# Splitting the postponed scatter of the first expert pair into two halves, one per token tile, run at pairs 4 and 11 through banks 0 and 1

A Trainium2 kernel in raw Bass, reviewed for correctness before it was run.

## The reference

~~~python
import math
import jax
import jax.numpy as jnp
from jax import lax
import numpy as np
D_MODEL = 2048
BATCH = 1
SEQ = 256
DEPTH = 1
CHUNK = 64
N_META = 16
CONV_WIDTH = D_MODEL // 2
CONV_GROUPS = 8
CONV_KERNEL = 31
HEAD_DIM = 128
N_DELTA_HEADS = (D_MODEL // 2) // HEAD_DIM
DELTA_WIDTH = N_DELTA_HEADS * HEAD_DIM
SHORT_CONV = 4
MIX_WIDTH = CONV_WIDTH + DELTA_WIDTH
N_GROUPS = 4
EXPERTS_PER_GROUP = 8
N_EXPERTS = N_GROUPS * EXPERTS_PER_GROUP
TOP_K = 2
D_EXPERT = 512
EPS = 1e-6
IN_COLS = 2 * CONV_WIDTH + 4 * DELTA_WIDTH + 2 * N_DELTA_HEADS
kernel_name = 'hybrid_conformer_deltanet_hmoe'
def rmsnorm(x, g):
    xf = x.astype(jnp.float32)
    y = xf * lax.rsqrt(jnp.mean(xf * xf, axis=-1, keepdims=True) + EPS)
    return (y * g.astype(jnp.float32)).astype(x.dtype)
def causal_depthwise_conv(x, w):
    k = w.shape[0]
    xp = jnp.pad(x, ((0, 0), (k - 1, 0), (0, 0)))
    return lax.conv_general_dilated(
        xp, w[:, None, :].astype(x.dtype), window_strides=(1,), padding='VALID',
        dimension_numbers=('NWC', 'WIO', 'NWC'), feature_group_count=x.shape[-1])
def split_in_proj(p):
    c, dl, h = CONV_WIDTH, DELTA_WIDTH, N_DELTA_HEADS
    idx = [c, 2 * c, 2 * c + 3 * dl, 2 * c + 4 * dl, 2 * c + 4 * dl + h]
    return jnp.split(p, idx, axis=-1)
def conformer_conv(glu_a, glu_b, w_dw, b_dw, ln_g, ln_b):
    y = glu_a * jax.nn.sigmoid(glu_b)
    y = causal_depthwise_conv(y, w_dw) + b_dw.astype(y.dtype)
    b_, l_, _ = y.shape
    yg = y.reshape(b_, l_, CONV_GROUPS, CONV_WIDTH // CONV_GROUPS).astype(jnp.float32)
    mu = jnp.mean(yg, axis=-1, keepdims=True)
    var = jnp.mean(jnp.square(yg - mu), axis=-1, keepdims=True)
    yg = (yg - mu) * lax.rsqrt(var + EPS)
    y = yg.reshape(b_, l_, CONV_WIDTH) * ln_g.astype(jnp.float32) + ln_b.astype(jnp.float32)
    return jax.nn.silu(y).astype(glu_a.dtype)
def chunk_gated_delta_rule(q, k, v, beta, g):
    b_, l_, h_, d_ = q.shape
    pad = (-l_) % CHUNK
    def prep(t):
        t = jnp.pad(t, ((0, 0), (pad, 0)) + ((0, 0),) * (t.ndim - 2))
        t = t.reshape((b_, -1, CHUNK) + t.shape[2:])
        return jnp.moveaxis(t, 3, 2)
    q, k, v, beta, g = prep(q), prep(k), prep(v), prep(beta), prep(g)
    gc = jnp.cumsum(g, axis=-1)
    incl = jnp.tril(jnp.ones((CHUNK, CHUNK), dtype=bool))
    strict = jnp.tril(jnp.ones((CHUNK, CHUNK), dtype=bool), -1)
    decay = jnp.exp(jnp.where(incl, gc[..., :, None] - gc[..., None, :], -jnp.inf))
    kb = k * beta[..., None]
    vb = v * beta[..., None]
    m = jnp.einsum('bnhid,bnhjd->bnhij', kb, k) * decay
    a_mat = jnp.where(strict, m, 0.0) + jnp.eye(CHUNK, dtype=jnp.float32)
    rhs = jnp.concatenate([vb, kb * jnp.exp(gc)[..., None]], axis=-1)
    sol = lax.linalg.triangular_solve(a_mat, rhs, left_side=True, lower=True, unit_diagonal=True)
    u, w = sol[..., :d_], sol[..., d_:]
    intra = jnp.einsum('bnhid,bnhjd->bnhij', q, k) * decay
    q_dec = q * jnp.exp(gc)[..., None]
    k_dec = k * jnp.exp(gc[..., -1:] - gc)[..., None]
    g_last = jnp.exp(gc[..., -1])
    xs = tuple(jnp.moveaxis(t, 1, 0) for t in (u, w, q_dec, k_dec, intra, g_last))
    def step(s, inp):
        u_c, w_c, qd_c, kd_c, intra_c, gl_c = inp
        v_new = u_c - jnp.einsum('bhcd,bhde->bhce', w_c, s)
        o_c = jnp.einsum('bhcd,bhde->bhce', qd_c, s) + jnp.einsum('bhij,bhje->bhie', intra_c, v_new)
        s = s * gl_c[..., None, None] + jnp.einsum('bhcd,bhce->bhde', kd_c, v_new)
        return s, o_c
    s0 = jnp.zeros((b_, h_, d_, d_), jnp.float32)
    _, o = lax.scan(step, s0, xs)
    o = jnp.transpose(o, (1, 0, 3, 2, 4)).reshape(b_, -1, h_, d_)
    return o[:, pad:]
def gated_deltanet(qkv, z, beta_logit, decay_logit, sc_w, a_log, dt_bias, norm_g):
    b_, l_, _ = qkv.shape
    qkv = jax.nn.silu(causal_depthwise_conv(qkv, sc_w))
    q, k, v = (t.reshape(b_, l_, N_DELTA_HEADS, HEAD_DIM).astype(jnp.float32)
               for t in jnp.split(qkv, 3, axis=-1))
    q = q * lax.rsqrt(jnp.sum(q * q, axis=-1, keepdims=True) + EPS) * (HEAD_DIM ** -0.5)
    k = k * lax.rsqrt(jnp.sum(k * k, axis=-1, keepdims=True) + EPS)
    beta = jax.nn.sigmoid(beta_logit.astype(jnp.float32))
    g = -jnp.exp(a_log.astype(jnp.float32)) * jax.nn.softplus(
        decay_logit.astype(jnp.float32) + dt_bias.astype(jnp.float32))
    o = chunk_gated_delta_rule(q, k, v, beta, g)
    o = o * lax.rsqrt(jnp.mean(o * o, axis=-1, keepdims=True) + EPS) * norm_g.astype(jnp.float32)
    o = o * jax.nn.silu(z.reshape(b_, l_, N_DELTA_HEADS, HEAD_DIM).astype(jnp.float32))
    return o.reshape(b_, l_, DELTA_WIDTH).astype(z.dtype)
def hier_moe(u, w_group, b_group, w_router, b_router, w_gate, w_up, w_down):
    b_, l_, d_ = u.shape
    t = u.reshape(-1, d_)
    glog = (t @ w_group).astype(jnp.float32) + b_group.astype(jnp.float32)
    gprob = jax.nn.softmax(glog, axis=-1)
    gsel = jnp.argmax(glog, axis=-1)
    p_group = jnp.take_along_axis(gprob, gsel[:, None], axis=-1)
    elog = ((t @ w_router).astype(jnp.float32) + b_router.astype(jnp.float32)).reshape(
        -1, N_GROUPS, EXPERTS_PER_GROUP)
    elog_sel = jnp.take_along_axis(elog, gsel[:, None, None], axis=1)[:, 0]
    top_v, top_i = lax.top_k(elog_sel, TOP_K)
    w_k = jax.nn.softmax(top_v, axis=-1) * p_group
    within = jnp.sum(jax.nn.one_hot(top_i, EXPERTS_PER_GROUP, dtype=jnp.float32) * w_k[..., None], axis=1)
    comb = jax.nn.one_hot(gsel, N_GROUPS, dtype=jnp.float32)[:, :, None] * within[:, None, :]
    comb = comb.reshape(-1, N_EXPERTS).astype(t.dtype)
    out = jnp.zeros_like(t)
    for gi in range(N_GROUPS):
        sl = slice(gi * EXPERTS_PER_GROUP, (gi + 1) * EXPERTS_PER_GROUP)
        hg = jnp.einsum('nd,edf->nef', t, w_gate[sl])
        hu = jnp.einsum('nd,edf->nef', t, w_up[sl])
        hid = jax.nn.silu(hg) * hu * comb[:, sl, None]
        out = out + jnp.einsum('nef,efd->nd', hid, w_down[sl])
    return out.reshape(b_, l_, d_)
def setup_inputs(seed: int = 0) -> dict:
    key = jax.random.key(seed)
    ks = jax.random.split(key, 24)
    f32 = jnp.float32
    def nrm(k, shape, scale):
        return jax.random.normal(k, shape, f32) * scale
    dt = jnp.exp(jax.random.uniform(ks[9], (DEPTH, N_DELTA_HEADS), f32, math.log(1e-3), math.log(1e-1)))
    return {
        'x': nrm(ks[0], (BATCH, SEQ, D_MODEL), 1.0),
        'meta': nrm(ks[1], (N_META, D_MODEL), 1.0),
        'attn_norm': 1.0 + nrm(ks[2], (DEPTH, D_MODEL), 0.02),
        'w_in': nrm(ks[3], (DEPTH, D_MODEL, IN_COLS), D_MODEL ** -0.5),
        'conv_dw_w': nrm(ks[4], (DEPTH, CONV_KERNEL, CONV_WIDTH), CONV_KERNEL ** -0.5),
        'conv_dw_b': nrm(ks[5], (DEPTH, CONV_WIDTH), 0.02),
        'conv_ln_g': 1.0 + nrm(ks[6], (DEPTH, CONV_WIDTH), 0.02),
        'conv_ln_b': nrm(ks[7], (DEPTH, CONV_WIDTH), 0.02),
        'short_conv_w': nrm(ks[8], (DEPTH, SHORT_CONV, 3 * DELTA_WIDTH), SHORT_CONV ** -0.5),
        'a_log': jnp.log(jax.random.uniform(ks[10], (DEPTH, N_DELTA_HEADS), f32, 1.0, 16.0)),
        'dt_bias': dt + jnp.log(-jnp.expm1(-dt)),
        'delta_norm_g': 1.0 + nrm(ks[11], (DEPTH, HEAD_DIM), 0.02),
        'w_out': nrm(ks[12], (DEPTH, MIX_WIDTH, D_MODEL), MIX_WIDTH ** -0.5),
        'ffn_norm': 1.0 + nrm(ks[13], (DEPTH, D_MODEL), 0.02),
        'w_group': nrm(ks[14], (DEPTH, D_MODEL, N_GROUPS), D_MODEL ** -0.5),
        'b_group': nrm(ks[15], (DEPTH, N_GROUPS), 0.01),
        'w_router': nrm(ks[16], (DEPTH, D_MODEL, N_EXPERTS), D_MODEL ** -0.5),
        'b_router': nrm(ks[17], (DEPTH, N_EXPERTS), 0.01),
        'w_gate': nrm(ks[18], (DEPTH, N_EXPERTS, D_MODEL, D_EXPERT), D_MODEL ** -0.5),
        'w_up': nrm(ks[19], (DEPTH, N_EXPERTS, D_MODEL, D_EXPERT), D_MODEL ** -0.5),
        'w_down': nrm(ks[20], (DEPTH, N_EXPERTS, D_EXPERT, D_MODEL), D_EXPERT ** -0.5),
        'final_norm': 1.0 + nrm(ks[21], (D_MODEL,), 0.02),
    }
def reference(x, meta, attn_norm, w_in, conv_dw_w, conv_dw_b, conv_ln_g, conv_ln_b,
              short_conv_w, a_log, dt_bias, delta_norm_g, w_out, ffn_norm, w_group,
              b_group, w_router, b_router, w_gate, w_up, w_down, final_norm):
    b_ = x.shape[0]
    meta_b = jnp.broadcast_to(meta[None].astype(x.dtype), (b_, N_META, D_MODEL))
    h = jnp.concatenate([meta_b, x], axis=1)
    for l in range(DEPTH):
        u = rmsnorm(h, attn_norm[l])
        glu_a, glu_b, qkv, z, beta_logit, decay_logit = split_in_proj(u @ w_in[l])
        y_conv = conformer_conv(glu_a, glu_b, conv_dw_w[l], conv_dw_b[l], conv_ln_g[l], conv_ln_b[l])
        y_delta = gated_deltanet(qkv, z, beta_logit, decay_logit, short_conv_w[l],
                                 a_log[l], dt_bias[l], delta_norm_g[l])
        h = h + jnp.concatenate([y_conv, y_delta], axis=-1) @ w_out[l]
        u = rmsnorm(h, ffn_norm[l])
        h = h + hier_moe(u, w_group[l], b_group[l], w_router[l], b_router[l],
                         w_gate[l], w_up[l], w_down[l])
    return rmsnorm(h, final_norm)[:, N_META:]
_drawn_inputs = setup_inputs
def setup_inputs(seed=0):
    import zlib
    import numpy as np
    out = dict(_drawn_inputs(seed))
    spreads = {}
    factors = {'attn_norm': 3.403,
     'conv_ln_g': 12.531,
     'conv_ln_b': 24.536,
     'delta_norm_g': 3.714,
     'ffn_norm': 2.875,
     'b_group': 177.141,
     'b_router': 5.294,
     'final_norm': 21.144,
     'conv_dw_b': 3.368}
    for name, (base, spread) in spreads.items():
        noise = np.random.default_rng([zlib.crc32(name.encode()), seed]).standard_normal(out[name].shape)
        drawn = base * np.exp(spread * noise) if base else spread * noise
        out[name] = jnp.asarray(drawn.astype(out[name].dtype))
    for name, factor in factors.items():
        out[name] = (out[name] * factor).astype(out[name].dtype)
    return out
~~~

## The kernel before

This version passed the check below.

Parts that the change does not touch are left out, as marked.

~~~python
from contextlib import ExitStack
import concourse.bass as bass
import numpy as np
from concourse import mybir
F32 = mybir.dt.float32
I32 = mybir.dt.int32
U32 = mybir.dt.uint32
ALU = mybir.AluOpType
ACT = mybir.ActivationFunctionType
AX = mybir.AxisListType.X
P = 128
D = 2048
KD = D // P
META = 16
SEQ = 256
TT = SEQ // P
T = META + SEQ
HD = 128
NH = 8
CW = 1024
TAPS = 31
SHORT = 4
QKV = 3 * NH
NG = 4
EPG = 8
NE = NG * EPG
FE = 512
KF = FE // P
CAP = 64
EPS = 1e-6
NEG = 3e38
SLOTS = 12
SLOT = 2048
BIG = 4096
BANK = 512
PAIRS = NE // 2
AS_FREED = 16
POSTPONED_TO = 11
IN_HALVES = (1, 2, 3, 4, AS_FREED + 1)
HISTORY = TAPS - 1 - META
C_ID, C_UP, C_LOW, C_SUP, C_ONE, C_I64, C_I32, C_FOLD = 0, 128, 256, 384, 512, 640, 704, 736
C_FOLD4 = 736 + 36
C_HEAD = C_FOLD4 + 16
C_END = C_HEAD + 4
LEVELS = [1, 2, 4, 8, 16, 32, 64]
CHUNKS = [(0, META), (META, P), (META + P, P)]
PK = 4 * META
GROUPS = [(c, hh) for hh in range(2) for c in range(3)]
def shape_constants():
    i, j = np.arange(P)[:, None], np.arange(P)[None, :]
    cst = np.zeros((P, C_END), np.float32)
    cst[:, C_ID:C_ID + P] = i == j
    cst[:, C_UP:C_UP + P] = i <= j
    cst[:, C_LOW:C_LOW + P] = i > j
    cst[:, C_SUP:C_SUP + P] = i < j
    cst[:, C_ONE:C_ONE + P] = 1
    cst[:, C_I64:C_I64 + CAP] = np.arange(CAP)
    cst[:, C_I32:C_I32 + NE] = np.arange(NE)
    cst[:, C_FOLD:C_FOLD + 36] = i % CAP == np.arange(36)
    cst[:, C_FOLD4:C_FOLD4 + 16] = i % 32 == np.arange(16)
    cst[:, C_HEAD:C_HEAD + 4] = i // META == np.arange(4)
    masks = np.zeros((P, len(LEVELS), P), np.float32)
    for n, b in enumerate(LEVELS):
        masks[:, n] = (i // (2 * b) == j // (2 * b)) & (i // b % 2 == 1) & (j // b % 2 == 0)
# ... lines 65 to 87 left out
HALVES = (slice(0, CAP), slice(CAP, P))
A_BANKS, Y_BANKS, X_BANKS = (3, 7), (4, 2), (6, 5)
JOIN = len(LEVELS) - 1
PE_AT, ACT_AT, DVE_AT, POOL_AT = (delta_counts(e) for e in ("pe", "act", "dve", "pool"))
FIRST_COLUMN = {"a": 0, "b": CW, "c": 2 * CW, "z": 2 * CW + QKV * P}
BLOCKS = [("b", 0), ("a", 0)]
# ... lines 94 to 96 left out
def tile_order():
    tiles, b = [], 0
    while b < len(BLOCKS):
        kind, first = BLOCKS[b]
        if kind == "b":
# ... lines 102 to 110 left out
TILES = tile_order()
LAST_C = [max(n for n, tl in enumerate(TILES) if tl[0] == "c" and tl[1] % 8 // 4 == hh) for hh in range(2)]
LAST_V = [max(n for n, tl in enumerate(TILES) if tl[0] == "c" and tl[1] // 4 == 4 + hh) for hh in range(2)]
C_ORDER = [tl[1] for tl in TILES if tl[0] == "c"]
TILES_THROUGH = [1 + max(n for n, tl in enumerate(TILES) if tl[2] == b) for b in range(len(BLOCKS))]
K_ORDER = list(range(8, 16)) + list(range(8))
FREED = [1 if s % 4 == 3 else len(BLOCKS) // 3 + 1 for s in range(SLOTS)]
SLOT_USES = len(BLOCKS) // 3 + 1
def loads_through(b):
    return sum(2 if BLOCKS[i][0] == "ba" else 1 for i in range(b % 3, b + 1, 3))
N_ROWS, N_LATER = 8, 10
PAUSE_AFTER = [{"turn": 1}] + [{"turn": 1, "decay": 1, "a1": 1, "apply": 1}] * 2
def step_slots():
    slots = [None] * (4 * len(TILES))
    q = 0
    for c, hh in GROUPS:
        q = max(q, 4 * ((LAST_C[hh] + 1) if c else (LAST_V[hh] + 2)) + 2)
        for event in delta_events("pe", c):
            pause = PAUSE_AFTER[c].get(event, 0)
            slots[q:q + 1 + pause] = ([event] + ["pause"] * pause)[:max(0, len(slots) - q)]
            q += 1 + pause
    return [slots[i:i + 4] for i in range(0, len(slots), 4)]
STEP_SLOTS = step_slots()
DELTA_EVENTS = delta_events("pe", 2)
FIRST_STEP = LAST_V[0] + 2
HELD = [n for n in range(FIRST_STEP, len(TILES) - 1) if STEP_SLOTS[n + 1][0] == "lvl0"]
def unused(kind, channel):
    return META - SHORT + 1 if kind == "c" and channel < NH else 0
WARM = 7
UT_BY_DVE, UT_BY_ACT = (0, 1, "meta", 2, 4, 6), (3, 5, 7)
def at_dve(i):
    return UT_BY_DVE.index(i)
GATHER_FIRST = (5, 6, 4, 7)
SCALED_BY_ACT, STORE_ORDER = (4, 5), (0, 1, 2, 3, 4, 6, 5, 7)
SCATTER_BANKS, LAST_SCATTER_BANKS = (2, 7, 5, 6), (2, 7, 0, 1)
DOWN_BANKS, LAST_DOWN_BANKS = (3, 4), (5, 6)
TAPS_BEFORE = 11
TAPS_BETWEEN = 2
def hybrid_kernel(nc, x, meta, attn_norm, w_in, conv_dw_w, conv_dw_b, conv_ln_g, conv_ln_b, short_conv_w,
                  a_log, dt_bias, delta_norm_g, w_out, ffn_norm, w_group, b_group, w_router, b_router,
                  w_gate, w_up, w_down, final_norm, cst_in, masks_in, out):
    with ExitStack() as ctx:
        def sb(name, cols, dt=F32):
            return ctx.enter_context(nc.sbuf_tensor(name, [P, cols], dt))
        def sem(name):
            return ctx.enter_context(nc.semaphore(name))
# ... lines 157 to 175 left out
        banks = [ctx.enter_context(nc.psum_tensor(f"bank{i}", [P, BANK], F32))[:, :] for i in range(8)]
# ... lines 177 to 391 left out
        ssq4 = small[:, 396:400]
        def column_of(i):
            return (0, 2, 1, 3)[i % 4]
        def column(i):
            c = (0, 2, 1, 3)[i % 4]
            return slice(BANK * c, BANK * (c + 1))
# ... lines 398 to 409 left out
        def _(sp):
# ... lines 411 to 447 left out
            for n, k in enumerate(K_ORDER):
# ... lines 449 to 455 left out
                if n % 4 < 3:
                    sp.wait_ge(slot_free[n], len(BLOCKS) // 3)
                else:
                    sp.wait_ge(tile_done, TILES_THROUGH[len(BLOCKS) - 3 + n // 4])
                sp.dma_start(w_slots[n], w_out_v[k]).then_inc(slot_full[n], 16)
            sp.wait_ge(delta_dve, DVE_AT[(GROUPS[-1], "back")])
            sp.dma_start(h_res, x_v).then_inc(h_loaded, 16)
            def expert_of(view, e, ahead, *half):
                return view[(ahead + e,) + half] if isinstance(e, int) else view[(slice(ahead, NE),) + half][e]
            def load_gate(e, ahead, u, x_, again=False):
                if isinstance(u, int) and u + ahead < 2:
                    for s in (0, 1, 2, 3):
# ... lines 468 to 519 left out
            sp.wait_ge(gated, 2 * NH)
            sp.wait_ge(tile_done, len(TILES))
            sp.wait_ge(conv_tap, 8 * TAPS)
            sp.dma_start(region_m[:, 4864:4864 + 3 * FE], gate_v[2][:, 0:3 * FE]).then_inc(spare_full, 16)
# ... lines 524 to 575 left out
            for n, i in enumerate(STORE_ORDER):
                if i in SCALED_BY_ACT:
                    sp.wait_ge(fin_scaled, SCALED_BY_ACT.index(i) + 1)
                else:
                    sp.wait_ge(fin_dve, [j for j in STORE_ORDER if j not in SCALED_BY_ACT].index(i) + 1)
                sp.dma_start(out_v[:, i // 4, column(i)], un[:, i // 4, column(i)]).then_inc(out_stored, 16)
            sp.wait_ge(out_stored, 16 * 4 * TT)
        @block.tensor
        def _(pe):
# ... lines 585 to 803 left out
            def project_out(t, chunks, quarters=range(4)):
                for n_k in chunks:
                    if n_k < SLOTS:
                        pe.wait_ge(slot_full[n_k], 16 * (loads_through(len(BLOCKS) - 3 + n_k // 4) + 1))
                    else:
                        pe.wait_ge(extra_full[n_k - SLOTS], 16)
# ... lines 810 to 851 left out
            for q, tile_read in enumerate((tile_read0, tile_read1)):
                pe.wait_ge(tile_read, len(TILES) // 2)
                for _ in project_out(0, range(4), (q,)):
                    pass
# ... lines 856 to 884 left out
            for n_k, _ in enumerate(project_out(1, range(SLOTS))):
                if n_k >= 3:
                    next(first_router, None)
            for _ in first_router:
                pass
# ... lines 890 to 896 left out
            mm(ranks[:, 0:NE], supper, oh1[:, 0, :], start=True, stop=True)
            mm(ranks[:, NE:2 * NE], ones, oh1[:, 0, :], start=True, stop=False).then_inc(ranks_done, 1)
            last_chunks(2, SLOTS, KD)
            router_product(1, 0)
# ... lines 901 to 906 left out
            router_turn(1, 3)
            router_product(1, 3)
            router_logits(1)
            def first_gather(t, g):
                for k in range(4):
                    c0 = P * (4 * g + k)
                    last = mm(banks[GATHER_FIRST[g]][:, P * k:P * (k + 1)], un[:, t, c0:c0 + P], sel_g[:, t, :],
                              start=t == k == 0, stop=t == TT - 1, skip_group_check=True)
                return last
            pe.wait_ge(h_ready, 4 * TT)
            pe.wait_ge(un_ready, 4)
            pe.wait_ge(sel_first, 1)
            first_gather(0, 0)
            first_gather(0, 1)
            first_gather(0, 2)
            pe.wait_ge(route_dve, TT)
            mm(ranks[:, NE:2 * NE], supper, oh1[:, 1, :], start=False, stop=True).then_inc(ranks_done, 1)
            first_gather(0, 3)
            pe.wait_ge(un_ready, 8)
            pe.wait_ge(sel_ready, 1)
            for g in range(4):
                first_gather(1, g).then_inc(gather_done, 1)
            mm(ranks[:, 2 * NE:], ones, oh1[:, 0, :], start=True, stop=False)
            mm(ranks[:, 2 * NE:], ones, oh1[:, 1, :], start=False, stop=True).then_inc(totals_done, 1)
            def gather(p, held=False):
                pe.wait_ge(sel_ready, p + 1)
                if not isinstance(p, int) or p > (2 if held else 1):
                    pe.wait_ge(scatter_read, 8 * p - (16 if held else 8))
                for g in range(4):
                    pe.wait_ge(gather_read, 4 * p + g - 1)
                    for k in range(4):
                        c0 = P * (4 * g + k)
                        for t in range(TT):
                            last = mm(banks[5 + g % 2][:, P * k:P * (k + 1)], un[:, t, c0:c0 + P], sel_g[:, t, :],
                                      start=t == 0, stop=t == TT - 1)
                    last.then_inc(gather_done, 1)
            def turn_weights(p, held=False):
                if isinstance(p, int) and p == 1:
                    pe.wait_ge(selw_ready, 1)
                elif not isinstance(p, int) or p > 0:
                    pe.wait_ge(scatter_read, 8 * p - (10 if held else 2))
                else:
                    pe.wait_ge(selw_first, 1)
                for t in range(TT):
                    last = tr(banks[7][:, P * t:P * (t + 1)], sel_w[:, t, :], ident)
                last.then_inc(selw_turned, 1)
            def gate_up(p, x_, between=None):
                u = 2 * p + x_
                for quarter in range(4):
                    is_up, second = quarter // 2, quarter % 2
                    if quarter == 0 and (not isinstance(u, int) or u > 0):
                        pe.wait_ge(silu_gate, u)
                    if quarter == 2 and (not isinstance(u, int) or u > 0):
                        pe.wait_ge(hid_ready, u)
                    up_in_halves = isinstance(u, int) and u in IN_HALVES
                    moved = isinstance(u, int) and u in (2, 4)
                    if moved and quarter == 0 and u == 2:
                        pe.wait_ge(spare_full, 16 * 6)
                    elif moved and quarter == 0:
                        pe.wait_ge(gate4_full, 16)
                    elif moved and quarter == 1 and u == 2:
                        pe.wait_ge(gate2_full, 16)
                    if quarter == (1 if moved else 0):
                        pe.wait_ge(gate_full[x_], 16 * (p + 1))
                    if quarter == 2 and up_in_halves:
# ... lines 972 to 975 left out
                    for k in range(8 * second, 8 * second + 8):
                        if x_ == 0 and not is_up and k % 4 == 0:
                            pe.wait_ge(gather_read, 4 * p + k // 4 + 1)
                        for i in range(2):
# ... lines 980 to 985 left out
                            last = mm(banks[is_up][CAP * i:CAP * (i + 1), 0:FE // 2], uTe[:, k, CAP * x_:CAP * (x_ + 1)],
                                      w[:, c0:c0 + FE // 2], start=k == 0, stop=k == KD - 1)
                        if isinstance(u, int) and u == 0 and quarter == 0 and k % 4 == 3:
                            last.then_inc(first_quarter, 1)
                    if quarter == 1:
                        last.then_inc(gate_done, 1)
                    if isinstance(u, int) and u + 1 in IN_HALVES and quarter == 2:
                        last.then_inc(up_half_done, 1)
                    if quarter == 3:
# ... lines 995 to 1001 left out
            def down_part(w, x_, n_f, f, q, to=DOWN_BANKS):
# ... lines 1003 to 1006 left out
                return last
            def down(p, x_, turned_between=None):
                u = 2 * p + x_
                pe.wait_ge(hidt_ready, u + 1)
                if not isinstance(u, int) or u > 0:
                    pe.wait_ge(y_act, u)
                    pe.wait_ge(y_dve, u)
                pe.wait_ge(d_full[x_][1], 16 * (p + 1))
                for n_f, f in enumerate((2, 3)):
                    for q in range(2):
                        if turned_between is not None and n_f == q == 1:
                            pe.wait_ge(hid_ready, turned_between + 1)
                        down_part(down_w, x_, n_f, f, q)
                if turned_between is not None:
                    turn_hidden(turned_between)
                pe.wait_ge(d_full[x_][0], 16 * (p + 1))
                for q in range(2):
                    for n_f, f in ((2, 0), (3, 1)):
                        last = down_part(down_w, x_, n_f, f, q)
                    last.then_inc((down_half, down_done)[q], 1)
            def last_down(p, r):
                u = 2 * p + 1
                pe.wait_ge(hidt_ready, u + 1)
                pe.wait_ge(d_full[1][1], 16 * (p + 1))
                for n_f, f in enumerate((2, 3)):
                    for q in range(2):
                        down_part(last_down_w, 1, n_f, f, q, LAST_DOWN_BANKS)
                pe.wait_ge(d_full[1][0], 16 * (p + 1))
                for q in range(2):
                    for n_f, f in ((2, 0), (3, 1)):
                        if q == 0 and f == 1:
                            pe.wait_ge(last_quarter_full, 16 * (r + 1))
                        last = down_part(last_down_w, 1, n_f, f, q, LAST_DOWN_BANKS)
                    last.then_inc((down_half, down_done)[q], 1)
            def scatter_first():
                pe.wait_ge(selw_ready, POSTPONED_TO)
                n_before = 8 * (POSTPONED_TO - 2)
                for i in range(8):
                    if i >= 4:
                        pe.wait_ge(scatter_read, n_before + i - 3)
                    mm(banks[SCATTER_BANKS[i % 4]], sel_wT0[:, P * (i // 4):P * (i // 4 + 1)],
                       ypair0[column_of(i)], start=True, stop=True).then_inc(scatter_done, 1)
                pe.wait_ge(scatter_read, n_before + 8)
            def scatter(p, sb=SCATTER_BANKS, held=False):
                pe.wait_ge(selw_ready, p + 1)
                pe.wait_ge(y_dve, 2 * p + 2)
                for i in range(8):
                    if i == 2:
                        pe.wait_ge(y_act, 2 * p + 2)
                    if i >= len(sb):
                        pe.wait_ge(scatter_read, 8 * p - (8 if held else 0) + i - len(sb) + 1)
                    mm(banks[sb[i % len(sb)]], sel_wT[:, P * (i // 4):P * (i // 4 + 1)],
                       ypair[column_of(i)], start=True, stop=True).then_inc(scatter_done, 1)
            def turns(p, held=False):
                pe.wait_ge(hid_ready, 2 * p + 1)
                turn_weights(p, held)
                turn_hidden(2 * p)
            def pair(p, first_pair, last_pair, r=None, held=False):
                def between():
                    turns(p)
                    if isinstance(p, int):
                        pe.wait_ge(plan_ready, 1)
                    down(p, 0)
                if first_pair:
                    gate_up(p, 1, between)
                else:
                    if not isinstance(p, int) or p > 1:
                        scatter(p - 1, held=held)
                    turns(p, held)
                    gate_up(p, 1)
                    down(p, 0, 2 * p + 1 if last_pair else None)
                if last_pair:
                    last_down(p, r)
                else:
                    gather(p + 1, held)
                    pe.wait_ge(hid_ready, 2 * p + 2)
                    turn_hidden(2 * p + 1)
                    gate_up(p + 1, 0)
                    down(p, 1)
            def one_round(r):
                if not isinstance(r, int):
                    gather(r * PAIRS)
                gate_up(r * PAIRS, 0)
                pair(r * PAIRS, True, False)
                if isinstance(r, int):
                    pair(1, False, False, held=True)
                    with pe.Fori(2, AS_FREED // 2 - 1) as i:
                        pair(i, False, False, held=True)
                    pair(AS_FREED // 2 - 1, False, False, held=True)
                    pair(AS_FREED // 2, False, False, held=True)
                    with pe.Fori(AS_FREED // 2 + 1, POSTPONED_TO) as i:
                        pair(i, False, False, held=True)
                    scatter_first()
                with pe.Fori(POSTPONED_TO if isinstance(r, int) else 1, PAIRS - 1) as i:
                    pair(r * PAIRS + i, False, False)
                pair(r * PAIRS + PAIRS - 1, False, True, r)
                scatter(r * PAIRS + PAIRS - 1, LAST_SCATTER_BANKS)
            one_round(0)
            rounds = read_rounds(pe)
            with pe.If(rounds > 1):
                with pe.Fori(1, rounds) as r:
                    one_round(r)
        @block.scalar
        def _(act):
            act_fn = nc.scalar.activation
            own = Order(act, order_act)
            table = ""
            def use_table(name):
                nonlocal table
                if name != table:
                    act.preload_act_table_set(name)
                table = name
            def ln_exp_table():
                use_table("natural_log_exp_and_others")
            ln_exp_table()
            def rstd_of(i, m):
                own.then(act_fn(lnt[0:m, i:i + 1], ssq[0:m, i:i + 1], ACT.Ln, bias=EPS, scale=1.0 / D))
                own.settle()
# ... lines 1125 to 1331 left out
            def silu(u):
                act.wait_ge(gate_done, u + 1)
                if not isinstance(u, int) or u > 0:
                    act.wait_ge(hid_ready, u)
                act_fn(hs, banks[0][:, 0:FE // 2], ACT.Silu).then_inc(silu_gate, 1)
            def take_hidden(u, x_):
# ... lines 1338 to 1340 left out
            def take_weights(p):
                act.wait_ge(selw_turned, p + 1)
                act_fn(sel_wT0 if isinstance(p, int) and p == 0 else sel_wT, banks[7][:, 0:SEQ], ACT.Copy).then_inc(selw_ready, 1)
            def take_y(u, x_, bank=DOWN_BANKS[1]):
                act.wait_ge(down_done, u + 1)
# ... lines 1346 to 1348 left out
                last.then_inc(y_act, 1)
            def pair(p, last_pair):
                take_hidden(2 * p, 0)
                take_weights(p)
# ... lines 1353 to 1380 left out
            for t in range(TT):
                for q in range(4):
                    act.wait_ge(scatter_read, first_added + 4 * t + q)
                    v = column(q)
                    own.then(act_fn(junk2[:, v], h_res[:, t, v], ACT.Square, accum_out=ssp[:, q:q + 1]))
# ... lines 1386 to 1397 left out
        def _(dve):
# ... lines 1399 to 1403 left out
            def square_half(t):
                dve.wait_ge((x_loaded0, x_loaded1)[t], 16)
                v = x_in[:, t, D // 2:]
                step(stt(out=region_h[:, D // 2:D], in0=v, scalar=1.0, in1=v, op0=ALU.mult, op1=ALU.mult,
                         accum_out=half_ssq[:, t:t + 1]))
                ts(half_bias[:, t:t + 1], half_ssq[:, t:t + 1], 1.0 / D, EPS, ALU.mult, ALU.add).then_inc(x_squared, 1)
            def normalise_half(t):
                dve.wait_ge(rstd_ready, 2 + t)
                v = x_in[:, t, 0:D // 2]
                ts(v, v, rstd[:, t + 1:t + 2], None, ALU.mult).then_inc(x_normed, 1)
            def take_x(i):
                t, g = i // 4, i % 4
# ... lines 1416 to 1419 left out
            dve.wait_ge(rstd_ready, 1)
            ts(m_in, m_in, rstd[0:META, 0:1], None, ALU.mult).then_inc(m_normed, 1)
            normalise_half(0)
            square_half(1)
# ... lines 1424 to 1440 left out
            def gates():
# ... lines 1442 to 1446 left out
                dtb3 = dt_b[:, :].unsqueeze(1).to_broadcast([P, 3, NH])
                tt(tb[:, :, :], ba_tok[:, :, NH:], dtb3, ALU.add).then_inc(gate_dve, 1)
                dve.wait_ge(gate_dve, 1)
                stt(out=ta[:, :, :], in0=tb[:, :, :], scalar=-1.0, in1=tb[:, :, :], op0=ALU.mult, op1=ALU.max)
                ts(gdec[:, :, :], tb[:, :, :], 0.0, None, ALU.max).then_inc(gate_dve, 1)
                dve.wait_ge(gate_act, 4)
                tt(gdec[:, :, :], gdec[:, :, :], ta[:, :, :], ALU.add).then_inc(gate_dve, 1)
                dve.wait_ge(gate_dve, 3)
                stt(out=gdec[:, :, :], in0=gdec[:, :, :], scalar=-1.0, in1=ea.unsqueeze(1).to_broadcast([P, 3, NH]),
                    op0=ALU.mult, op1=ALU.mult).then_inc(gate_dve, 1)
                ts(beta[:, :, :], beta[:, :, :], 1.0, None, ALU.add).then_inc(gate_dve, 1)
                dve.wait_ge(gate_dve, 5)
                dve.reciprocal(beta[:, :, :], beta[:, :, :]).then_inc(gate_dve, 1)
                dve.wait_ge(gate_dve, 6)
                for n, (one, all_) in enumerate(((g_pk, gdec), (beta_pk, beta))):
                    step(tt(head_part, all_[0:PK, 0, :].rearrange("p (s j) -> p s j", s=2),
                            of_head.unsqueeze(1).to_broadcast([PK, 2, 4]), ALU.mult))
                    dve.tensor_reduce(one, head_part, AX, ALU.add).then_inc(gate_dve, 1)
                    dve.wait_ge(gate_dve, 7 + n)
            def short_conv(n, i):
# ... lines 1467 to 1480 left out
            def delta_packed(g):
# ... lines 1482 to 1484 left out
                dve.wait_ge(delta_act, ACT_AT[(g, "turn")])
                dve.tensor_reduce(kk[rows4, 0:1], scratch[rows4, 0, :], AX, ALU.add).then_inc(delta_dve, 1)
                yield
                dve.wait_ge(delta_act, ACT_AT[(g, "decay")])
                own.then(tt(decay[rows4, 0, 0:PK], decay[rows4, 0, 0:PK], banks[5][rows4, 0:PK], ALU.mult))
                step(tt(coef_b[rows4, 0:1], beta_pk[:, hh:hh + 1], rk[rows4, 0:1], ALU.mult))
                step(tt(coef_s[rows4, 0:1], coef_b[rows4, 0:1], rk[rows4, 0:1], ALU.mult))
                ts(decay[rows4, 0, 0:PK], decay[rows4, 0, 0:PK], coef_s[rows4, 0:1], None, ALU.mult).then_inc(delta_dve, 1)
                yield
                dve.wait_ge(delta_pe, PE_AT[(g, "lvl0")])
                tt(y_inv[rows4, 0, 0:PK], ident[rows4, 0:PK], banks[3][rows4, 0:PK], ALU.subtract)
                tt(x_inv[rows4, 0, 0:PK], ident[rows4, 0:PK], lmask[0][rows4, 0, 0:PK], ALU.subtract).then_inc(delta_dve, 1)
                yield
                ts(r_tok[rows4, 0, :], r_tok[rows4, 0, :], coef_b[rows4, 0:1], None, ALU.mult).then_inc(delta_dve, 1)
                for v in range(1, n_levels(0)):
                    yield
# ... lines 1501 to 1509 left out
            def delta():
                dve.wait_ge(gexp_ready, 7)
                for g in GROUPS:
# ... lines 1513 to 1523 left out
                    dve.tensor_reduce(kk[0:m], scratch[0:m], AX, ALU.add)
                    dve.tensor_reduce(qq[0:m], x_inv[0:m], AX, ALU.add).then_inc(delta_dve, 1)
                    yield
                    dve.wait_ge(delta_act, ACT_AT[(g, "decay")])
# ... lines 1528 to 1569 left out
                    else:
                        dve.wait_ge(delta_pool, POOL_AT[(g, "fade")])
                        tt(state[:, hs4], state[:, hs4], bk[6], ALU.add).then_inc(delta_dve, 1)
                    dve.wait_ge(delta_act, ACT_AT[(g, "norm")])
                    step(stt(out=coef_o, in0=ro, scalar=HD ** -0.5, in1=rq, op0=ALU.mult, op1=ALU.mult))
# ... lines 1575 to 1587 left out
            def conv():
                for j0 in range(0, 8, 2):
                    for tap in range(TAPS):
                        for j in (j0, j0 + 1):
# ... lines 1592 to 1595 left out
                            stt(out=acc, in0=glu[:, j, tap:tap + SEQ], scalar=dw_w[:, tap, j:j + 1],
                                in1=acc if tap else cols[:, 33 + j:34 + j].to_broadcast([P, SEQ]),
                                op0=ALU.mult, op1=ALU.add).then_inc(conv_tap, 1)
                yield 8
            n_gated = n_silu_z = 0
# ... lines 1601 to 1671 left out
            for i in range(4):
                pr = mixT[:, 2 * i:2 * i + 2, :]
                dve.wait_ge(ln_pe, i + 2)
                stt(out=pr, in0=banks[4 + i][:, :].rearrange("p (c n) -> p c n", c=2), scalar=-1.0 / P, in1=pr,
                    op0=ALU.mult, op1=ALU.add).then_inc(ln_dve, 1)
            for i in range(4):
                pr = mixT[:, 2 * i:2 * i + 2, :]
# ... lines 1679 to 1708 left out
            def exponents(t):
                ts(ngm[:, t:t + 1], gm8[:, t, 0:1], -1.0, None, ALU.mult).then_inc(route_first, 1)
                tt(dv[:, t:t + 1], ev[:, t, 1:2], ev[:, t, 0:1], ALU.subtract).then_inc(route_second, 1)
            def weights(t):
# ... lines 1713 to 1720 left out
                own.settle()
                step(tt(comb3[:, t, 0:NE], comb3[:, t, 0:NE], oh2[:, t, :], ALU.add))
            def rank(t):
                dve.wait_ge(ranks_done, t + 1)
                step(stt(out=rank3[:, t, 0:NE], in0=ranks[:, NE * t:NE * (t + 1)], scalar=1.0, in1=oh1[:, t, :],
                         op0=ALU.add, op1=ALU.mult))
                step(ts(rank3[:, t, 0:NE], rank3[:, t, 0:NE], -1.0, None, ALU.add))
            i64 = cst[:, C_I64:C_I64 + CAP]
            def select_gather(t, e):
                for x_ in range(2):
                    last = ts(sel_g[:, t, CAP * x_:CAP * (x_ + 1)], i64, rank3[:, t, bass.ds(e + x_, 1)], None, ALU.is_equal)
                return last
            def select_weights(t, e):
# ... lines 1734 to 1737 left out
            def add_out(t, q):
                dve.wait_ge(out_done, 4 * t + q + 1)
                v = h_res[:, t, BANK * q:BANK * (q + 1)]
                tt(v, v, banks[4 * t + q][:, :], ALU.add).then_inc(h_ready, 1)
            def take_turned(t, g):
                i = 4 * t + g
# ... lines 1744 to 1772 left out
            def plan():
                dve.wait_ge(totals_done, 1)
                step(dve.tensor_reduce(cmx, ranks[:, 2 * NE:], AX, ALU.max))
                for i in range(1, SEQ // CAP):
                    own.then(ts(rnd[:, i - 1:i], cmx, float(i * CAP), None, ALU.is_gt))
                own.settle()
                step(dve.tensor_reduce(cmx, rnd, AX, ALU.add))
                step(ts(cmx, cmx, 1.0, None, ALU.add))
                own.then(dve.tensor_copy(rounds_i[:, 0:1], cmx))
                step(ts(rnd[:, 0:1], cmx, float(8 * PAIRS), -7.0, ALU.mult, ALU.add))
                dve.tensor_copy(rounds_i[:, 1:2], rnd[:, 0:1]).then_inc(plan_ready, 1)
            def select(e):
                for t in range(TT):
                    select_weights(t, e)
                    last = select_gather(t, e)
                last.then_inc(sel_ready, 1)
            def take_gathered(p):
                for g in range(4):
                    dve.wait_ge(gather_done, 4 * p + g + 1)
                    tt(uTe[:, 4 * g:4 * g + 4, :], bk[GATHER_FIRST[g] if isinstance(p, int) and p == 0 else 5 + g % 2], b4(g_ffn_pm[:, 4 * g:4 * g + 4]), ALU.mult
                       ).then_inc(gather_read, 1)
            def gated_hidden(u):
                dve.wait_ge(silu_gate, u + 1)
                if not isinstance(u, int) or u > 0:
                    dve.wait_ge(hid_turned, u)
                dve.wait_ge(gu_done, u + 1)
                tt(hid, hs, banks[1][:, 0:FE // 2], ALU.mult).then_inc(hid_ready, 1)
            def take_y(u, x_, bank=DOWN_BANKS[0]):
                dve.wait_ge(down_half, u + 1)
                for v in range(2):
                    to = ypair0 if isinstance(u, int) and u < 2 else ypair
                    last = dve.tensor_copy(to[2 * v][CAP * x_:CAP * (x_ + 1), :], banks[bank][CAP * v:CAP * (v + 1), :])
                last.then_inc(y_dve, 1)
            def add_block(i, sb):
                v = h_res[:, i // 4, column(i)]
                tt(v, v, banks[sb[i % len(sb)]][:, :], ALU.add).then_inc(scatter_read, 1)
            def add_scattered(p, sb=SCATTER_BANKS, held=False):
                for i in range(8):
                    dve.wait_ge(scatter_done, 8 * p - (8 if held else 0) + i + 1)
                    add_block(i, sb)
            def pair(p, e, first_pair, last_pair, held=False):
                if not first_pair and (not isinstance(p, int) or p > 1):
                    add_scattered(p - 1, held=held)
                if not last_pair:
                    dve.wait_ge(selw_turned, p + 1)
                    select(e + 2)
                gated_hidden(2 * p + 1)
                take_y(2 * p, 0)
                if not last_pair:
                    take_gathered(p + 1)
                    gated_hidden(2 * p + 2)
                take_y(2 * p + 1, 1, (LAST_DOWN_BANKS if last_pair else DOWN_BANKS)[0])
            def one_round(r):
                if not isinstance(r, int):
                    add_scattered(r * PAIRS - 1, LAST_SCATTER_BANKS)
                    dve.wait_ge(selw_turned, r * PAIRS)
                    nxt = ts(rank3[:, :, 0:NE], rank3[:, :, 0:NE], -float(CAP), None, ALU.add)
                    nxt.then_inc(next_ranks, 1)
                    dve.wait_ge(next_ranks, r)
                    select(0)
                take_gathered(r * PAIRS)
                if isinstance(r, int):
                    plan()
                gated_hidden(r * NE)
                pair(r * PAIRS, 0, True, False)
                if isinstance(r, int):
                    pair(1, 2, False, False)
                    with dve.Fori(2, POSTPONED_TO) as i:
                        pair(i, 2 * i, False, False, True)
                    add_scattered(POSTPONED_TO - 1, held=True)
                with dve.Fori(POSTPONED_TO if isinstance(r, int) else 1, PAIRS - 1) as i:
                    pair(r * PAIRS + i, 2 * i, False, False)
                pair(r * PAIRS + PAIRS - 1, NE - 2, False, True)
            one_round(0)
            rounds = read_rounds(dve)
            with dve.If(rounds > 1):
                with dve.Fori(1, rounds) as r:
                    one_round(r)
            def scaled(t, q):
                v = column(q)
                ins = stt(out=un[:, t, v], in0=h_res[:, t, v], scalar=rsh[:, t:t + 1], in1=fin_b[:, v],
                          op0=ALU.mult, op1=ALU.mult)
                ins.then_inc(fin_dve, 1)
            first_added = dve.value_load(rounds_i[0:1, 1:2], min_val=8 * PAIRS - 7, max_val=8 * PAIRS * (SEQ // CAP) - 7)
            for i in range(8):
                dve.wait_ge(scatter_done, first_added + i)
                add_block(i, LAST_SCATTER_BANKS)
                if i == 5:
                    dve.wait_ge(fin_act, 1)
                    dve.wait_ge(fin_loaded, 16)
                    scaled(0, 0)
            for q in range(1, 4):
                scaled(0, q)
            dve.wait_ge(fin_act, 2)
            for q in (2, 3):
                scaled(1, q)
        @block.gpsimd
        def _(pool):
# ... lines 1871 to 1915 left out
            read_rounds(pool)
            first_added = pool.value_load(rounds_i[0:1, 1:2], min_val=8 * PAIRS - 7, max_val=8 * PAIRS * (SEQ // CAP) - 7)
            pool.wait_ge(fin_loaded, 16)
            for i in SCALED_BY_ACT:
                pool.wait_ge(scatter_read, first_added + i)
                v = column(i)
                pool.tensor_tensor(un[:, 1, v], h_res[:, 1, v], fin_b[:, v], ALU.mult).then_inc(fin_multiplied, 1)
_INS = ["x", "meta", "attn_norm", "w_in", "conv_dw_w", "conv_dw_b", "conv_ln_g", "conv_ln_b", "short_conv_w",
        "a_log", "dt_bias", "delta_norm_g", "w_out", "ffn_norm", "w_group", "b_group", "w_router", "b_router",
        "w_gate", "w_up", "w_down", "final_norm"]
def kernel(**inputs):
    import numpy as _np
    import concourse.bacc as _bacc
    from concourse import mybir as _mybir
    from concourse.bass_utils import run_bass_kernel_spmd as _run
    nc = _bacc.Bacc("TRN2", target_bir_lowering=False, num_devices=1)
    arrays, args = {}, []
    named = [(n, _np.ascontiguousarray(inputs[n])) for n in _INS]
    named += list(zip(("cst_in", "masks_in"), shape_constants()))
    for name, a in named:
        arrays[f"in_{name}_dram"] = a
        args.append(nc.dram_tensor(f"in_{name}_dram", a.shape, _mybir.dt.from_np(a.dtype), kind="ExternalInput").ap())
    args.append(nc.dram_tensor("out_0_dram", (1, SEQ, D), F32, kind="ExternalOutput").ap())
# ... lines 1939 to 1942 left out
~~~

## The change

The scatter of expert pair 0 is held back in `ypair0` and `sel_wT0`, and used to run as one block of eight matmuls before pair 11. The change runs token tile 0's four blocks before pair 4 and token tile 1's four before pair 11. It sends them through banks 0 and 1, which are idle once the hidden values of the coming pair's first expert have been computed, so the usual scatter can follow at once in its own four banks. `held` becomes a count of blocks still owed (8, then 4, then 0), so the waits on `scatter_read` and `scatter_done` stay exact.

~~~diff
--- before.py
+++ after.py
@@ -34,9 +34,9 @@
 BIG = 4096
 BANK = 512
 PAIRS = NE // 2
 AS_FREED = 16
-POSTPONED_TO = 11
+POSTPONED_TO = (4, 11)
 IN_HALVES = (1, 2, 3, 4, AS_FREED + 1)
 HISTORY = TAPS - 1 - META
 C_ID, C_UP, C_LOW, C_SUP, C_ONE, C_I64, C_I32, C_FOLD = 0, 128, 256, 384, 512, 640, 704, 736
 C_FOLD4 = 736 + 36
@@ -927,25 +927,25 @@
             for g in range(4):
                 first_gather(1, g).then_inc(gather_done, 1)
             mm(ranks[:, 2 * NE:], ones, oh1[:, 0, :], start=True, stop=False)
             mm(ranks[:, 2 * NE:], ones, oh1[:, 1, :], start=False, stop=True).then_inc(totals_done, 1)
-            def gather(p, held=False):
+            def gather(p, held=0):
                 pe.wait_ge(sel_ready, p + 1)
                 if not isinstance(p, int) or p > (2 if held else 1):
-                    pe.wait_ge(scatter_read, 8 * p - (16 if held else 8))
+                    pe.wait_ge(scatter_read, 8 * p - 8 - held)
                 for g in range(4):
                     pe.wait_ge(gather_read, 4 * p + g - 1)
                     for k in range(4):
                         c0 = P * (4 * g + k)
                         for t in range(TT):
                             last = mm(banks[5 + g % 2][:, P * k:P * (k + 1)], un[:, t, c0:c0 + P], sel_g[:, t, :],
                                       start=t == 0, stop=t == TT - 1)
                     last.then_inc(gather_done, 1)
-            def turn_weights(p, held=False):
+            def turn_weights(p, held=0):
                 if isinstance(p, int) and p == 1:
                     pe.wait_ge(selw_ready, 1)
                 elif not isinstance(p, int) or p > 0:
-                    pe.wait_ge(scatter_read, 8 * p - (10 if held else 2))
+                    pe.wait_ge(scatter_read, 8 * p - 2 - held)
                 else:
                     pe.wait_ge(selw_first, 1)
                 for t in range(TT):
                     last = tr(banks[7][:, P * t:P * (t + 1)], sel_w[:, t, :], ident)
@@ -1037,32 +1037,32 @@
                         if q == 0 and f == 1:
                             pe.wait_ge(last_quarter_full, 16 * (r + 1))
                         last = down_part(last_down_w, 1, n_f, f, q, LAST_DOWN_BANKS)
                     last.then_inc((down_half, down_done)[q], 1)
-            def scatter_first():
-                pe.wait_ge(selw_ready, POSTPONED_TO)
-                n_before = 8 * (POSTPONED_TO - 2)
-                for i in range(8):
-                    if i >= 4:
-                        pe.wait_ge(scatter_read, n_before + i - 3)
-                    mm(banks[SCATTER_BANKS[i % 4]], sel_wT0[:, P * (i // 4):P * (i // 4 + 1)],
-                       ypair0[column_of(i)], start=True, stop=True).then_inc(scatter_done, 1)
-                pe.wait_ge(scatter_read, n_before + 8)
-            def scatter(p, sb=SCATTER_BANKS, held=False):
+            def scatter_first(t):
+                p = POSTPONED_TO[t]
+                n_before = 8 * (p - 2) + 4 * t
+                pe.wait_ge(hid_ready, 2 * p + 1)
+                for i in range(4):
+                    if i >= 2:
+                        pe.wait_ge(scatter_read, n_before + i - 1)
+                    mm(banks[i % 2], sel_wT0[:, P * t:P * (t + 1)], ypair0[column_of(i)], start=True, stop=True
+                       ).then_inc(scatter_done, 1)
+            def scatter(p, sb=SCATTER_BANKS, held=0):
                 pe.wait_ge(selw_ready, p + 1)
                 pe.wait_ge(y_dve, 2 * p + 2)
                 for i in range(8):
                     if i == 2:
                         pe.wait_ge(y_act, 2 * p + 2)
                     if i >= len(sb):
-                        pe.wait_ge(scatter_read, 8 * p - (8 if held else 0) + i - len(sb) + 1)
+                        pe.wait_ge(scatter_read, 8 * p - held + i - len(sb) + 1)
                     mm(banks[sb[i % len(sb)]], sel_wT[:, P * (i // 4):P * (i // 4 + 1)],
                        ypair[column_of(i)], start=True, stop=True).then_inc(scatter_done, 1)
-            def turns(p, held=False):
+            def turns(p, held=0):
                 pe.wait_ge(hid_ready, 2 * p + 1)
                 turn_weights(p, held)
                 turn_hidden(2 * p)
-            def pair(p, first_pair, last_pair, r=None, held=False):
+            def pair(p, first_pair, last_pair, r=None, held=0):
                 def between():
                     turns(p)
                     if isinstance(p, int):
                         pe.wait_ge(plan_ready, 1)
@@ -1088,17 +1088,20 @@
                     gather(r * PAIRS)
                 gate_up(r * PAIRS, 0)
                 pair(r * PAIRS, True, False)
                 if isinstance(r, int):
-                    pair(1, False, False, held=True)
-                    with pe.Fori(2, AS_FREED // 2 - 1) as i:
-                        pair(i, False, False, held=True)
-                    pair(AS_FREED // 2 - 1, False, False, held=True)
-                    pair(AS_FREED // 2, False, False, held=True)
-                    with pe.Fori(AS_FREED // 2 + 1, POSTPONED_TO) as i:
-                        pair(i, False, False, held=True)
-                    scatter_first()
-                with pe.Fori(POSTPONED_TO if isinstance(r, int) else 1, PAIRS - 1) as i:
+                    pair(1, False, False, held=8)
+                    with pe.Fori(2, POSTPONED_TO[0]) as i:
+                        pair(i, False, False, held=8)
+                    scatter_first(0)
+                    with pe.Fori(POSTPONED_TO[0], AS_FREED // 2 - 1) as i:
+                        pair(i, False, False, held=4)
+                    pair(AS_FREED // 2 - 1, False, False, held=4)
+                    pair(AS_FREED // 2, False, False, held=4)
+                    with pe.Fori(AS_FREED // 2 + 1, POSTPONED_TO[1]) as i:
+                        pair(i, False, False, held=4)
+                    scatter_first(1)
+                with pe.Fori(POSTPONED_TO[1] if isinstance(r, int) else 1, PAIRS - 1) as i:
                     pair(r * PAIRS + i, False, False)
                 pair(r * PAIRS + PAIRS - 1, False, True, r)
                 scatter(r * PAIRS + PAIRS - 1, LAST_SCATTER_BANKS)
             one_round(0)
@@ -1805,13 +1808,19 @@
                 last.then_inc(y_dve, 1)
             def add_block(i, sb):
                 v = h_res[:, i // 4, column(i)]
                 tt(v, v, banks[sb[i % len(sb)]][:, :], ALU.add).then_inc(scatter_read, 1)
-            def add_scattered(p, sb=SCATTER_BANKS, held=False):
+            def add_first(t):
+                n_before = 8 * (POSTPONED_TO[t] - 2) + 4 * t
+                for i in range(4):
+                    dve.wait_ge(scatter_done, n_before + i + 1)
+                    v = h_res[:, t, column(i)]
+                    tt(v, v, banks[i % 2][:, :], ALU.add).then_inc(scatter_read, 1)
+            def add_scattered(p, sb=SCATTER_BANKS, held=0):
                 for i in range(8):
-                    dve.wait_ge(scatter_done, 8 * p - (8 if held else 0) + i + 1)
+                    dve.wait_ge(scatter_done, 8 * p - held + i + 1)
                     add_block(i, sb)
-            def pair(p, e, first_pair, last_pair, held=False):
+            def pair(p, e, first_pair, last_pair, held=0):
                 if not first_pair and (not isinstance(p, int) or p > 1):
                     add_scattered(p - 1, held=held)
                 if not last_pair:
                     dve.wait_ge(selw_turned, p + 1)
@@ -1836,12 +1845,15 @@
                 gated_hidden(r * NE)
                 pair(r * PAIRS, 0, True, False)
                 if isinstance(r, int):
                     pair(1, 2, False, False)
-                    with dve.Fori(2, POSTPONED_TO) as i:
-                        pair(i, 2 * i, False, False, True)
-                    add_scattered(POSTPONED_TO - 1, held=True)
-                with dve.Fori(POSTPONED_TO if isinstance(r, int) else 1, PAIRS - 1) as i:
+                    with dve.Fori(2, POSTPONED_TO[0]) as i:
+                        pair(i, 2 * i, False, False, 8)
+                    add_first(0)
+                    with dve.Fori(*POSTPONED_TO) as i:
+                        pair(i, 2 * i, False, False, 4)
+                    add_first(1)
+                with dve.Fori(POSTPONED_TO[1] if isinstance(r, int) else 1, PAIRS - 1) as i:
                     pair(r * PAIRS + i, 2 * i, False, False)
                 pair(r * PAIRS + PAIRS - 1, NE - 2, False, True)
             one_round(0)
             rounds = read_rounds(dve)
~~~

## The check

The check is the build for the chip, then a run in the instruction-level simulator with its race detector on. The run must end, and the outputs must be finite and agree with the reference within bounds. The ways it can end:

A. it passes
B. a data race: two accesses to the same memory (SBUF, PSUM or DRAM) that nothing orders, a PSUM bank conflict among them
C. a semaphore race: a wait that different increments can meet, or an increment or clear that is not ordered with a wait and can change what the wait sees
D. deadlock or hang: instructions wait on each other for ever, whether the build finds the cycle, the simulator stops, or the run times out
E. NaN or inf turns up in an output or on the way
F. wrong values: finite, but they differ from the reference by more than the check allows
G. a read of memory that was never written or still holds another tile's data, or an access out of bounds
H. the build refuses the kernel: no space, an operand or instruction that the hardware rules do not allow, or a check of the builder such as low-precision accumulation
I. the chip stops the program with an error

## The review, before the run

**Counts.**
- Pairs 2 and 3 run `scatter(1)` and `scatter(2)` with `held=8`, giving counts 1 to 16. `scatter_first(0)` has `n_before = 8*2 + 0 = 16` and gives 17 to 20.
- Pair 4 starts `scatter(3, held=4)` at `24 - 4 = 20`. Pair 10 ends at `72 - 4 + 8 = 76`.
- `scatter_first(1)` has `8*9 + 4 = 76` and ends at 80. Pair 11 starts `scatter(10)` at 80.
- DVE uses the same bases, and the totals seen by `first_added` are unchanged.

**Gather and turn waits.** In pair p, `gather(p+1)` waits for `8p - held`, exactly the end of `scatter(p-1)`. `turn_weights(p)` waits for `8p - 2 - held`, the sixth block, which is the last use of bank 7. Both are right for 8, 4 and 0.

**Banks 0 and 1 before the new matmuls.** `pe.wait_ge(hid_ready, 2 * p + 1)` means DVE has finished `gated_hidden(2p)`, which read bank 1 after waiting for `silu_gate`. ACT has therefore finished with bank 0. DVE reaches that increment in pair p-1, before `add_first`, so there is no cycle.

**Inside `scatter_first`.** Blocks 2 and 3 wait for `n_before + 1` and `n_before + 2`, the reads of blocks 0 and 1. This is safe.

**Banks 0 and 1 afterwards.** `gate_up(p, 1)` follows `scatter(p-1)`, whose block 4 waits for 21 (or 81). All four `add_first` reads are done by then. Every new group uses `start=True`, so accumulation is clean.

**Banks 2, 7, 5, 6.** The removed final wait is not needed for these, since the half scatter no longer writes them. The older readers are covered by the gather, `selw_ready` and hidden-turn waits.

**Operands.** PE has already seen `y_dve`, `y_act` and `selw_ready` well past pair 0. Slices and columns match: `P * t`, `column_of(i)`, `h_res[:, t, column(i)]`.

**h_res, the place that deserves the least trust.** Each add is `tt(v, v, banks[...])`, a read and write of the same columns by DVE. DVE never waits on its own `scatter_read`. From `add_first` to the `add_scattered` right behind it, successive adds to one block are ordered only through PE: PE waits on `scatter_read`, then raises `scatter_done`, on which DVE waits. The old `pe.wait_ge(scatter_read, n_before + 8)` after the postponed scatter is gone.

At t=0, `add_first(0)` writes `h_res[:, 0, column(0..3)]`, completing at 17, 18, 19 and 20. The next DVE work is `add_scattered(3, held=4)`, whose blocks 0 to 3 read and write the same four slices after waiting for `scatter_done` 21 to 24.

The last `scatter_read` value PE waited for before those matmuls is 18. `scatter(3)` adds such a wait only from `i >= len(sb)`, that is block 4. Its other waits (`selw_ready` 4, `y_dve` 8, `y_act` 8) date from before `add_first`.

Blocks 0 and 1 are therefore ordered. For blocks 2 and 3, no semaphore ties the write that ends at 19 or 20 to the later read on the same engine.

At t=1 the hazard is absent: tile 1 is blocks 4 to 7 of `scatter(10)`, and block 4 waits for 81.

Program order on DVE is the only thing left. The Trainium skill's VectorE page says the drain between operations does not make a same-engine read-after-write safe, though it measured that one intervening operation cured the stale read. Three operations intervene here, so the values would likely be right.

The kernel never relies on that elsewhere. `gates()` waits on `gate_dve` after its own writes, `plan()` settles each step, and `conv()` increments `conv_tap` on every tap although two channels alternate. That discipline suggests a detector that wants a semaphore for same-engine dependencies.

**Build.** `POSTPONED_TO` is now a tuple. A use in the parts left out would break the build, but every visible use was changed.

A 0.22, B 0.68, C 0.02, D 0.02, E 0.00, F 0.02, G 0.01, H 0.03, I 0.00
Forecast: B

## The result

The version failed with a data race.

~~~text
RaceCondition: Single-core race (core 0)
READ(region_h) without proper synchronization with prior op WRITE(region_h) which is DVE instruction #802, but this READ is only synchronized with DVE instructions through #801.
Prior Instruction I-8557 : DVE TensorTensor wait:S[scatter_done]>=19 out=[dt.float32@region_h_set+512:[[4096, 128], [1, 512]]] in=[dt.float32@region_h_set+512:[[4096, 128], [1, 512]], dt.float32@bank0_set:[[512, 128], [1, 512]]] op=AluOpType.add  update:S[scatter_read]++1
Current Instruction I-8580 : DVE TensorTensor wait:S[scatter_done]>=R[DVE_tmp_8577] out=[dt.float32@region_h_set+512:[[4096, 128], [1, 512]]] in=[dt.float32@region_h_set+512:[[4096, 128], [1, 512]], dt.float32@bank5_set:[[512, 128], [1, 512]]] op=AluOpType.add  update:S[scatter_read]++1
  F
~~~

## The repair

A later version passed the same check. Against the failing version:

~~~diff
--- before.py
+++ after.py
@@ -1809,18 +1809,19 @@
             def add_block(i, sb):
                 v = h_res[:, i // 4, column(i)]
                 tt(v, v, banks[sb[i % len(sb)]][:, :], ALU.add).then_inc(scatter_read, 1)
             def add_first(t):
                 n_before = 8 * (POSTPONED_TO[t] - 2) + 4 * t
                 for i in range(4):
                     dve.wait_ge(scatter_done, n_before + i + 1)
                     v = h_res[:, t, column(i)]
                     tt(v, v, banks[i % 2][:, :], ALU.add).then_inc(scatter_read, 1)
+                dve.wait_ge(scatter_read, n_before + 4)
             def add_scattered(p, sb=SCATTER_BANKS, held=0):
                 for i in range(8):
                     dve.wait_ge(scatter_done, 8 * p - held + i + 1)
                     add_block(i, sb)
             def pair(p, e, first_pair, last_pair, held=0):
                 if not first_pair and (not isinstance(p, int) or p > 1):
                     add_scattered(p - 1, held=held)
                 if not last_pair:
                     dve.wait_ge(selw_turned, p + 1)
~~~

## Why

**The fault.** `add_first(0)` and the next `add_scattered` read and write the same slices of `h_res`, and for two of the four slices nothing but DVE program order lies between them. The version before closed this gap on PE: its `scatter_first` waited from block 4 on for `n_before + i - 3`, which reaches `n_before + 4` and so covers all four adds of tile 0. The change's waits inside `scatter_first(0)` reach only `n_before + 2`; it also drops the final wait and puts nothing in its place.

**The order of events.**
- For t=0, `n_before` is 8 * (4 - 2) + 0 = 16. `add_first(0)` waits for `scatter_done` 17, 18, 19, 20, and its four adds raise `scatter_read` to 17, 18, 19, 20.
- The tool's prior instruction waits for `scatter_done` >= 19, reads bank0 and writes 512 columns at offset 512. That is i = 2: bank `i % 2` = 0, and `column_of(2)` is 1, so the offset is 512.
- PE's `scatter_first(0)` waits for 17 before block 2 and for 18 before block 3. It never waits for 19 or 20.
- DVE then enters `dve.Fori(*POSTPONED_TO)`. Its first trip is pair 4, which opens with `add_scattered(3, held=4)`. Block 2 there waits for `scatter_done` 8*3 - 4 + 2 + 1 = 23, held in a register, uses `SCATTER_BANKS[2]` = 5, and reads and writes column 1. This matches the tool's current instruction: a register wait, bank5, offset 512.
- On PE, blocks 0 to 3 of `scatter(3, held=4)` meet no wait on `scatter_read`. The first comes at `i >= len(sb)`, that is block 4, with value 21. So when DVE sees 23, it learns only what PE knew: adds through `scatter_read` 18.

The tool's "only synchronized with DVE instructions through #801", against a write by #802, fits this. The add that raised 18 is the last one known, and the add that raises 19 is the next. Blocks 0 and 1 pass because 17 and 18 were waited for.

Block 3 has the same gap (write ending at 20, later read after 24). The run stopped before it could report that; not run.

**The repair.** One line is added: `dve.wait_ge(scatter_read, n_before + 4)` at the end of `add_first`. DVE waits for its own fourth increment, 20 for t=0, so all four writes are complete before any later DVE instruction starts. Every visible increment of `scatter_read` is a DVE add, so the value is exact.

This cures the ordering; it does not hide it from the checker. It also leaves PE free to run ahead, which the old PE wait did not. No other line changes, so the bank choice, the counts and the `held` arithmetic did not need mending.

For t=1 the line waits for 80. By the arithmetic this is not needed for `h_res`: tile 1 is touched next by blocks 4 to 7 of `scatter(10)`, and block 4 waits for 81. No run separates the two uses of the line.

**Not settled.** Whether a wait for `n_before + 4` at the end of PE's `scatter_first` would also pass is not run. Whether the failing version computes right values is not shown either.

## On a chip

Probably no visible harm, though the order is not guaranteed by any semaphore. The Trainium skill's VectorE page says that the drain does not make a same-engine read-after-write safe, but also that one intervening DVE operation removed the stale reads it measured; by the code three adds stand between the write and the later read of the same block. No chip run is shown.

## The review in hindsight

The review was right, and the deciding step was comparing the last value PE had waited for with the values the DVE adds raise: "The last `scatter_read` value PE waited for before those matmuls is 18." From that it named blocks 2 and 3 as the unordered ones, and the tool reported block 2. It also cleared t=1 by the wait for 81 instead of treating both halves alike.

One support was quoted only in part. `conv()` was offered as a sign of discipline because it increments `conv_tap` on every tap, but an increment alone orders nothing, and no wait on it inside `conv()` is quoted. The waits in `gates()` after its own writes carry that point better. The clearing of banks 2, 7, 5 and 6 was stated without numbers; the repair left those lines alone and passed.

## What to carry to other kernels

When a wait is removed because the bank it guarded is no longer shared, list every other dependency it carried, including read-modify-write accumulators on the consuming engine. Two adds by one engine into one slice may be ordered only by a round trip through the producer; find the highest value the producer waits for before the increment that releases the second add. With fewer banks than blocks, in-loop waits written like these cover all but the last blocks, one per bank, so check those first, at each place the helper is called.
